# A change to a kernel

A Trainium2 kernel in Tile. Each change is traced through the code before it is run; then its result is given, and at the end why.

## The inputs

From the reference program:

~~~python
D_MODEL = 1024
BATCH = 1
SEQ = 512
DEPTH = 2
CHUNK = 64
Q_BLOCK = 128
HEAD_DIM = 128
N_MIX_HEADS = D_MODEL // HEAD_DIM
MIX_WIDTH = N_MIX_HEADS * HEAD_DIM
A_HEADS = N_MIX_HEADS // 2
B_HEADS = N_MIX_HEADS - A_HEADS
C_HEADS = N_MIX_HEADS // 2
D_HEADS = N_MIX_HEADS - C_HEADS
A_HALF = HEAD_DIM // 2
A_W = A_HEADS * HEAD_DIM
B_W = B_HEADS * HEAD_DIM
C_W = C_HEADS * HEAD_DIM
D_W = D_HEADS * HEAD_DIM
CONV_W = 4
ROPE_THETA = 10000.0
RMS_EPS = 1e-6
PLE_DIM = 256
N_GROUPS = 4
EXPERTS_PER_GROUP = 4
N_EXPERTS = N_GROUPS * EXPERTS_PER_GROUP
TOP_K_IN_GROUP = 2
EXPERT_FF = D_MODEL // 2
EVEN_SPLITS = (A_W, A_W, A_W, B_W, B_W, B_W, B_W, B_HEADS, B_HEADS)
ODD_SPLITS = (C_W, C_W, C_W, C_W, C_HEADS, C_HEADS, D_W, D_W, D_W, D_HEADS)
EVEN_IN = sum(EVEN_SPLITS)
ODD_IN = sum(ODD_SPLITS)
kernel_name = 'hybrid_chunk_causal_trunk'
_first_inputs = setup_inputs
_narrow_inputs = setup_inputs
~~~

The reference program's inputs, by name, type and shape:

~~~text
x: float32 [1, 512, 1024]
p: float32 [2, 1, 512, 256]
norm_mix: float32 [2, 1024]
norm_ffn: float32 [2, 1024]
norm_final: float32 [1024]
ab_w_in: float32 [1, 1024, 3592]
ab_w_out: float32 [1, 1024, 1024]
a_lam_q1: float32 [1, 64]
a_lam_k1: float32 [1, 64]
a_lam_q2: float32 [1, 64]
a_lam_k2: float32 [1, 64]
a_subln: float32 [1, 128]
b_conv: float32 [1, 4, 1024]
b_igate_bias: float32 [1, 4]
b_fgate_bias: float32 [1, 4]
b_norm: float32 [1, 128]
cd_w_in: float32 [1, 1024, 3596]
cd_w_out: float32 [1, 1024, 1024]
c_conv: float32 [1, 4, 1536]
c_a_log: float32 [1, 4]
c_dt_bias: float32 [1, 4]
c_norm: float32 [1, 128]
d_fgate_bias: float32 [1, 4]
moe_w_group: float32 [2, 1024, 4]
moe_b_group: float32 [2, 4]
moe_w_router: float32 [2, 1024, 16]
moe_b_router: float32 [2, 16]
moe_w_gate: float32 [2, 16, 1024, 512]
moe_w_up: float32 [2, 16, 1024, 512]
moe_w_down: float32 [2, 16, 512, 1024]
ple_w_gate: float32 [2, 1024, 1024]
ple_w_proj: float32 [2, 256, 1024]
~~~

## The kernel

This version passes the check below. Parts that the changes do not touch are left out, as marked.

~~~python
import math
from contextlib import ExitStack
import concourse.bass as bass
import concourse.tile as tile
from concourse import mybir
from concourse._compat import with_exitstack
F32 = mybir.dt.float32
F32R = mybir.dt.float32r
BF = mybir.dt.bfloat16
I32 = mybir.dt.int32
AF = mybir.ActivationFunctionType
OP = mybir.AluOpType
AX = mybir.AxisListType
S = 512
DM = 1024
T = 4
KD = 8
NH = 4
HD = 128
NE = 16
FF = 512
EPS = 1e-6
NEG = -1e30
NBLK = 23
C_ID, C_IOTA, C_I16, C_E128, C_ONE, C_PIDX, C_GLOB = 0, 128, 256, 272, 288, 289, 296
C_MT, C_CH, C_LT, C_SEL, C_LOAD = 296, 424, 552, 680, 896
C_MN, C_COS, C_SIN, C_EVEN = 1192, 1704, 2216, 1536
C_BAND, C_MP, C_MS, C_ODD, C_END = 2728, 3624, 3752, 1152, 3880
P_SUB, P_BN, P_CN, P_CB, P_CC, P_GE, P_GO, P_RB, P_END = 0, 1, 2, 3, 35, 83, 86, 89, 91
RB = {'v': 4, 'd': 10, 'c0': 12, 'c1': 12, 'c2': 1}
ODD_ORDER = ["C0", "C1", "V", "D0", "C2", "C3", ("C0", "C1"), "D1", ("D0", "C2"), "D2", "D3", ("C3", "D1", "D2", "D3")]
EVEN_OUT = [(0, 1, 2, 3), (4, 5, 6, 7)]
def _head(name):
    return int(name[1]) + (NH if name[0] == "D" else 0)
def _outs(heads):
    return [("out", nh, heads[i], heads[i + 1]) for nh in range(2) for i in range(0, len(heads), 2)]
def _layer_units(layer):
    if layer == 0:
        u = [("T", 2, k) for k in range(4)] + [("gates", 0)]
        for n in range(NH):
            u += [("F", 0, n), ("F", 1, n)]
        u += [("T", 5, k) for k in range(4)] + [("T", 6, k) for k in range(4)]
        for n in range(NH):
            u += [("F", 3, n), ("F", 4, n)]
        for heads in EVEN_OUT:
            u += _outs(heads)
    else:
        u = [("gates", 1)]
        for o in ODD_ORDER:
            if o == "V":
                u += [("T", 8, k) for k in range(4)]
            elif isinstance(o, tuple):
                u += _outs([_head(n) for n in o])
            else:
                u += [("F", i, int(o[1])) for i in ((0, 1, 2, 3) if o[0] == "C" else (6, 7))]
    if len(u) % 2:
        u += [("pad",)]
    u += [("router", layer), ("p", layer), ("pp", 0), ("pp", 1)]
    for e in range(NE + 1):
        u += [(m, e, k) if e < NE else ("pad",) for m in ("gate", "up") for k in range(4)]
        u += [("down", e - 1, k) if e else ("pad",) for k in range(4)]
    for nh in range(2):
        u += [("pg", nh, k) for k in range(4)]
    return u
UNITS = _layer_units(0) + _layer_units(1)
FIRST = [UNITS.index(("router", l)) // 2 + 2 for l in range(2)]
@with_exitstack
def tile_hybrid_trunk(ctx, tc, x, wst, gains, small, lam, cst, out, stop=None):
    nc = tc.nc
    const = ctx.enter_context(tc.tile_pool(name="const", bufs=1))
    st = ctx.enter_context(tc.tile_pool(name="st", bufs=2))
    psm = ctx.enter_context(tc.tile_pool(name="psm", bufs=4, space=bass.MemoryType.PSUM))
    psw = ctx.enter_context(tc.tile_pool(name="psw", bufs=4, space=bass.MemoryType.PSUM))
    dram = ctx.enter_context(tc.tile_pool(name="dram", bufs=1, space=bass.MemoryType.DRAM))
    mm = nc.tensor.matmul
    act = nc.scalar.activation
    stt = nc.vector.scalar_tensor_tensor
    ts = nc.vector.tensor_scalar
    tt = nc.vector.tensor_tensor
    nc.scalar.preload_act_table_set("natural_log_exp_and_others")
    h = const.tile([128, T, DM], F32, name="h")
    for t in range(T):
        nc.sync.dma_start(out=h[:, t, :], in_=x[t * 128:(t + 1) * 128, :])
    sm = const.tile([128, P_END], F32, name="sm")
    nc.gpsimd.dma_start(out=sm, in_=small)
    cs = const.tile([128, C_GLOB], F32, name="cs")
    nc.gpsimd.dma_start(out=cs, in_=cst[:, :C_GLOB])
    ident = cs[:, C_ID:C_ID + 128]
    iota = cs[:, C_IOTA:C_IOTA + 128]
    epsc = const.tile([128, 1], F32, name="epsc")
    nc.vector.memset(epsc, EPS)
    onesm = const.tile([128, 128], F32, name="onesm")
    nc.vector.memset(onesm, 1.0)
    onesb = const.tile([128, 128], BF, name="onesb")
    nc.vector.memset(onesb, 1.0)
    identb = const.tile([128, 128], BF, name="identb")
    nc.vector.tensor_copy(identb, ident)
    maskc = const.tile([128, 128], BF, name="maskc")
    maskq = const.tile([128, 128], BF, name="maskq")
    ltri = const.tile([128, 128], BF, name="ltri")
    sel = const.tile([36, NH, 128], F32R, name="sel")
    with tc.tile_pool(name="cload", bufs=1) as cl:
        c2 = cl.tile([128, C_LOAD], F32, name="c2")
        nc.gpsimd.dma_start(out=c2, in_=cst[:, C_MT:C_MT + C_LOAD])
        nc.vector.tensor_copy(maskq, c2[:, 0:128])
        nc.vector.tensor_copy(maskc, c2[:, 128:256])
        nc.vector.tensor_copy(ltri, c2[:, 256:384])
        nc.vector.tensor_copy(sel, c2[:36, 384:896].rearrange("p (h c) -> p h c", h=NH))
    class W:
        pos = 0
        raw = None
        pools = None
    def weights(cx, raw, split):
        W.pools = (cx.enter_context(tc.tile_pool(name="rawp", bufs=raw)),
                   cx.enter_context(tc.tile_pool(name="wp", bufs=split)))
    def unit(kind, a=None):
        while UNITS[W.pos][0] == "pad":
            W.pos += 1
        assert UNITS[W.pos][0] == kind, (UNITS[W.pos], kind)
        c, half = divmod(W.pos, 2)
        if half == 0 or W.raw is None:
            W.raw = W.pools[0].tile([128, 2, 1024], F32, name="raw")
            nc.sync.dma_start(out=W.raw, in_=wst[c])
        src = W.raw[:, half, :]
        hi = W.pools[1].tile([128, 1024], F32R, name="whi")
        nc.scalar.copy(hi, src)
        lo = W.pools[1].tile([128, 1024], F32R, name="wlo")
        nc.vector.tensor_sub(lo, src, hi.bitcast(F32))
        W.pos += 1
        if a:
            return (hi.rearrange("p (a b) -> p a b", a=a), lo.rearrange("p (a b) -> p a b", a=a))
        return hi, lo
    def mm3(ps, l, r, start, stop):
        mm(ps, l[0], r[0], start=start, stop=False)
        mm(ps, l[0], r[1], start=False, stop=False)
        mm(ps, l[1], r[0], start=False, stop=stop)
    def norm_tile(pool, t, gbc):
        sq = pool.tile([128, DM], F32, name="nsq")
        ss = st.tile([128, 2], F32, name="nss", bufs=4)
        act(sq, h[:, t, :], AF.Square, accum_out=ss[:, 0:1])
        act(ss[:, 1:2], ss[:, 0:1], AF.Ln, bias=epsc, scale=1.0 / DM)
        act(ss[:, 0:1], ss[:, 1:2], AF.Exp, scale=-0.5)
        xn = pool.tile([128, DM], F32, name="xn")
        stt(xn, h[:, t, :], ss[:, 0:1], gbc, op0=OP.mult, op1=OP.mult)
        return xn
    def to_T(src, t, xt):
        for half in range(2):
            ps = psw.tile([128, 4, 128], F32, name="w")
            for d in range(4):
                k = 4 * half + d
                nc.tensor.transpose(ps[:, d, :], src[:, k * 128:(k + 1) * 128], ident)
            o = (slice(None), slice(4 * half, 4 * half + 4), slice(t * 128, (t + 1) * 128))
            nc.scalar.copy(xt[0][o], ps)
            nc.vector.tensor_sub(xt[1][o], ps, xt[0][o].bitcast(F32))
    def gain_bc(pool, i):
        g = pool.tile([128, DM], F32, name="gbc", bufs=1)
        nc.scalar.dma_start(out=g, in_=gains[i:i + 1, :].to_broadcast([128, DM]))
        return g
    def proj_f(xt, w):
        ps = psm.tile([128, S], F32, name="m")
        for k in range(KD):
            mm3(ps, (w[0][:, k, :], w[1][:, k, :]), (xt[0][:, k, :], xt[1][:, k, :]), k == 0, k == KD - 1)
        return ps
    def proj_t(xt, emit):
        w = [unit("T", 2) for _ in range(4)]
        for t in range(T):
            ps = psm.tile([128, 512], F32, name="m")
            c = slice(t * 128, (t + 1) * 128)
            for k in range(KD):
                wk = w[k // 2]
                mm3(ps, (xt[0][:, k, c], xt[1][:, k, c]), (wk[0][:, k % 2, :], wk[1][:, k % 2, :]), k == 0, k == 7)
            emit(t, ps)
    def values(xt, v):
        def emit(t, ps):
            for n in range(NH):
                nc.scalar.copy(v[n][:, t, :HD], ps[:, n * 128:(n + 1) * 128])
        proj_t(xt, emit)
    def conv_silu(tmp, ps, wcol, o, scale=1.0):
        acc = tmp()
        act(acc, ps, AF.Copy, scale=sm[:, wcol + 3:wcol + 4])
        for j in range(1, 4):
            stt(acc[:, j:], ps[:, :S - j], sm[:, wcol + 3 - j:wcol + 4 - j], acc[:, j:], op0=OP.mult, op1=OP.add)
        e = tmp()
        nc.gpsimd.tensor_scalar(e, acc, -80.0, None, op0=OP.max)
        act(e, e, AF.Exp, scale=-1.0)
        act(e, e, AF.Ln, bias=1.0)
        act(e, e, AF.Exp, scale=-1.0)
        stt(o, acc, scale, e, op0=OP.mult, op1=OP.mult)
    def rows_split(r, rows):
        nc.vector.memset(r.bitcast(F32), 0.0)
        nc.scalar.copy(r[0:4, :], rows)
        nc.vector.tensor_sub(r[32:36, :], rows, r[0:4, :].bitcast(F32))
    def bcast(rows, n, which=None):
        ps = psw.tile([128, S], F32, name="w")
        mm(ps, (sel if which is None else which)[:, n, :], rows, start=True, stop=True)
        return ps
    def log_sigmoid_rows(r4, ps, r0, bias):
        f, a = r4(), r4()
        ts(f, ps[r0:r0 + 4, :], bias, None, op0=OP.add)
        ts(a, f, -1.0, None, op0=OP.mult)
        tt(a, a, f, op=OP.max)
        act(a, a, AF.Exp, scale=-1.0)
        act(a, a, AF.Ln, bias=1.0)
        stt(f, f, 0.0, a, op0=OP.min, op1=OP.subtract)
        return f, a
    def cols_of(c, rows):
        ps = psw.tile([128, T, NH], F32, name="w")
        for t in range(T):
            nc.tensor.transpose(ps[:, t, :], rows[:, t * 128:(t + 1) * 128], ident[:4, :4])
        nc.vector.tensor_copy(c, ps)
    def mean_ln(tmp, src, scale):
        sq = tmp()
        act(sq, src, AF.Square)
        ps = psw.tile([128, S], F32, name="w")
        mm(ps, onesm, sq, start=True, stop=True)
        l = tmp()
        act(l, ps, AF.Ln, bias=epsc, scale=scale)
        return l
    def out_proj(mix):
        m = len(mix)
        w = [unit("out", 2) for _ in range(m)]
        for t in range(T):
            c = slice(t * 128, (t + 1) * 128)
            for nh in range(2):
                ps = psm.tile([128, 512], F32, name="m")
                for j in range(m):
                    x_, w_ = mix[j], w[nh * m // 2 + j // 2]
                    mm3(ps, (x_[0][:, c], x_[1][:, c]), (w_[0][:, j % 2, :], w_[1][:, j % 2, :]), j == 0, j == m - 1)
                r = slice(nh * 512, (nh + 1) * 512)
                tt(h[:, t, r], h[:, t, r], ps, op=OP.add)
    def softmax_block(p, ps, n):
        nm = st.tile([128, 4], F32, name="nm", bufs=6)
        nc.vector.reduce_max(nm[:, 0:1], ps[:, :n], axis=AX.X)
        ts(nm[:, 1:2], nm[:, 0:1], -1.0, None, op0=OP.mult)
        act(p[:, :n], ps[:, :n], AF.Exp, bias=nm[:, 1:2], accum_out=nm[:, 2:3])
        nc.vector.reciprocal(nm[:, 3:4], nm[:, 2:3])
        return p, nm[:, 3:4]
    def put_T(wt, p, i):
        ps = psw.tile([128, 4, 128], F32, name="w")
        for j in range(i + 1):
            nc.tensor.transpose(ps[:, j, :], p[:, j * 128:(j + 1) * 128], ident)
        nc.scalar.copy(wt[:, :i + 1, i * 128:(i + 1) * 128], ps[:, :i + 1, :])
    def put_Tj(wt, p, i):
        ps = psw.tile([128, 4, 128], F32, name="w")
        for j in range(i + 1):
            nc.tensor.transpose(ps[:, j, :], p[:, j * 128:(j + 1) * 128], ident)
        for j in range(i + 1):
            nc.scalar.copy(wt[j][:, i * 128:(i + 1) * 128], ps[:, j, :])
    def pv(v, wt):
        o = psw.tile([128, S], F32, name="w")
        for j in range(T):
            w = wt[j] if isinstance(wt, list) else wt[:, j]
            mm(o[:, j * 128:], v[:, j, :HD], w[:, j * 128:], start=(j == 0), stop=(j == T - 1))
        return o
    def norm_T(pool, gi):
        xt = (pool.tile([128, KD, S], F32R, name="xth"), pool.tile([128, KD, S], F32R, name="xtl"))
        with tc.tile_pool(name="np", bufs=2) as np_:
            g = gain_bc(np_, gi)
            for t in range(T):
                to_T(norm_tile(np_, t, g), t, xt)
        return xt
    def finish(pool, src, bufs=7):
        hi = pool.tile([128, S], F32R, name="mixh", bufs=bufs)
        lo = pool.tile([128, S], F32R, name="mixl", bufs=bufs)
        nc.scalar.copy(hi, src)
        nc.vector.tensor_sub(lo, src, hi.bitcast(F32))
        return hi, lo
    def even_mixer():
        with ExitStack() as cx:
            xp = cx.enter_context(tc.tile_pool(name="xp", bufs=1))
            weights(cx, 2, 5)
            xt = norm_T(xp, 0)
            mp = cx.enter_context(tc.tile_pool(name="mp", bufs=2))
            tmp = lambda: mp.tile([128, S], F32, name="tmp", bufs=8)
            ce = mp.tile([128, C_EVEN], F32, name="ce", bufs=1)
# ... lines 276 to 279 left out
            acol = mp.tile([128, T, NH], F32, name="acol", bufs=1)
            ecol = mp.tile([128, T, NH], F32, name="ecol", bufs=1)
            mrs = mp.tile([36, S], F32R, name="mrs", bufs=1)
            lmb = st.tile([128, 4], F32, name="lmb", bufs=1)
            sgain = st.tile([128, 1], F32, name="sgain", bufs=1)
            nlam = lmb[:, 2:3]
            lm = mp.tile([128, 4, 64], F32, name="lm", bufs=1)
            nc.gpsimd.dma_start(out=lm, in_=lam[None].to_broadcast([128, 4, 64]))
            lmt = mp.tile([128, 2, 64], F32, name="lmt", bufs=1)
# ... lines 289 to 295 left out
            va = [mp.tile([128, T, HD + 1], F32, name="v", bufs=6) for _ in range(NH)]
# ... lines 297 to 314 left out
            for n in range(NH):
                qk = mp.tile([128, 2, S], F32, name="qk")
# ... lines 317 to 319 left out
                sw = mp.tile([128, 2, S], F32, name="sw", bufs=1)
# ... lines 321 to 325 left out
                wt = mp.tile([128, 4, S], F32, name="wt", bufs=1)
                for i in range(T):
                    nk = 128 * (i + 1)
                    pr = []
                    for m in range(2):
                        ps = psw.tile([128, S], F32, name="w")
# ... lines 332 to 335 left out
                    c1 = st.tile([128, 1], F32, name="c1", bufs=4)
                    tt(c1, pr[1][1], nlam, op=OP.mult)
                    ts(pr[1][0][:, :nk], pr[1][0][:, :nk], c1, None, op0=OP.mult)
                    stt(pr[0][0][:, :nk], pr[0][0][:, :nk], pr[0][1], pr[1][0][:, :nk], op0=OP.mult, op1=OP.add)
                    put_T(wt, pr[0][0], i)
# ... lines 341 to 345 left out
            vb = [mp.tile([128, T, HD + 1], F32, name="v", bufs=6) for _ in range(NH)]
# ... lines 347 to 349 left out
            og = mp.tile([128, T, 512], F32, name="og", bufs=1)
# ... lines 351 to 355 left out
            for n in range(NH):
                qk = mp.tile([128, 2, S], F32, name="qk")
# ... lines 358 to 363 left out
                at = mp.tile([128, 4, S], F32, name="wt", bufs=1)
                for j in range(T):
# ... lines 366 to 368 left out
                    ps = psw.tile([128, S], F32, name="w")
                    mm(ps[:, c], k[:, j * 128:(j + 1) * 128], q[:, c], start=True, stop=True)
                    tt(at[:, j, c], at[:, j, c], ps[:, c], op=OP.mult)
                nd = [psw.tile([128, 2, HD + 1], F32, name="w") for _ in range(2)]
# ... lines 373 to 376 left out
                dn = st.tile([128, 2, T], F32, name="dn")
# ... lines 378 to 388 left out
                act(dn[:, 1, :], dn[:, 1, :], AF.Ln, bias=epsc, scale=1.0 / HD)
                act(dn[:, 1, :], dn[:, 1, :], AF.Exp, scale=-0.5)
                for t in range(T):
                    stt(o3[:, t, :], o3[:, t, :], dn[:, 1, t:t + 1], og[:, t, n * 128:(n + 1) * 128],
                        op0=OP.mult, op1=OP.mult)
                ps = psw.tile([128, T, 128], F32, name="w")
                for t in range(T):
                    nc.tensor.transpose(ps[:, t, :], o3[:, t, :], ident)
                ps = ps.rearrange("p t d -> p (t d)")
                hi = mp.tile([128, S], F32R, name="mixh", bufs=7)
                lo = mp.tile([128, S], F32R, name="mixl", bufs=7)
                bn = sm[:, P_BN:P_BN + 1]
                act(hi, ps, AF.Copy, scale=bn)
                stt(lo, ps, bn, hi.bitcast(F32), op0=OP.mult, op1=OP.subtract)
                mixb.append((hi, lo))
            out_proj(mixb)
    def odd_mixer():
        with ExitStack() as cx:
            xp = cx.enter_context(tc.tile_pool(name="xp", bufs=1))
            weights(cx, 2, 4)
            xt = norm_T(xp, 2)
            mp = cx.enter_context(tc.tile_pool(name="mp", bufs=2))
            ring = ["c0"]
            tmp = lambda: mp.tile([128, S], F32, name=ring[0], bufs=RB[ring[0]])
            co = mp.tile([128, C_ODD], F32, name="co", bufs=1)
            nc.gpsimd.dma_start(out=co, in_=cst[:, C_BAND:C_BAND + C_ODD])
            band = lambda i: co[:, 128 * i:128 * i + 128][:, None, :].to_broadcast([128, T, 128])
            mpos = co[:, C_MP - C_BAND:C_MP - C_BAND + 128]
            mstr = co[:, C_MS - C_BAND:C_MS - C_BAND + 128]
            idb = ident[:, None, :].to_broadcast([128, T, 128])
            q3 = lambda a: a.rearrange("p (c i) -> p c i", c=T)
            blk = lambda a, c: a[:, c * 128:(c + 1) * 128]
            bcol = mp.tile([128, T, NH], F32, name="bcol", bufs=1)
            betc = mp.tile([128, T, NH], F32, name="betc", bufs=1)
            ktc = mp.tile([128, T, NH], F32, name="ktc", bufs=1)
            brs = mp.tile([36, S], F32R, name="brs", bufs=1)
            crs = mp.tile([36, S], F32R, name="crs", bufs=1)
            gps = proj_f(xt, unit("gates", 8))
            r4 = lambda: tmp()[0:4, :]
            one4 = cs[0:4, C_ONE:C_ONE + 1].to_broadcast([4, S])
            ea = st.tile([4, 1], F32, name="ea", bufs=1)
            act(ea, sm[0:4, P_GO + 1:P_GO + 2], AF.Exp)
            sp, sa = r4(), r4()
            ts(sp, gps[0:4, :], sm[0:4, P_GO:P_GO + 1], None, op0=OP.add)
            ts(sa, sp, -1.0, None, op0=OP.mult)
            tt(sa, sa, sp, op=OP.max)
            act(sa, sa, AF.Exp, scale=-1.0)
            act(sa, sa, AF.Ln, bias=1.0)
            stt(sp, sp, 0.0, sa, op0=OP.max, op1=OP.add)
            ts(sp, sp, ea, -1.0, op0=OP.mult, op1=OP.mult)
            for c in range(T):
                nc.vector.tensor_tensor_scan(blk(sa, c), blk(one4, c), blk(sp, c), 0.0, op0=OP.mult, op1=OP.add)
            cols_of(bcol, sa)
            rows_split(brs, sa)
            be = r4()
            ts(be, gps[32:36, :], -80.0, None, op0=OP.max)
            act(be, be, AF.Exp, scale=-1.0)
            act(be, be, AF.Ln, bias=1.0)
            act(be, be, AF.Exp, scale=-1.0)
            cols_of(betc, be)
            act(ktc, bcol, AF.Exp)
            tt(ktc, ktc, betc, op=OP.mult)
            lf, fc = log_sigmoid_rows(r4, gps, 64, sm[64:68, P_GO:P_GO + 1])
            nc.vector.tensor_tensor_scan(fc, one4, lf, 0.0, op0=OP.mult, op1=OP.subtract)
            rows_split(crs, fc)
            mix = {}
            def mixer_c(o_, n):
                q, k, v = tmp(), tmp(), tmp()
                conv_silu(tmp, proj_f(xt, unit("F", 8)), P_CC + 4 * n, q)
                conv_silu(tmp, proj_f(xt, unit("F", 8)), P_CC + 4 * (NH + n), k)
                conv_silu(tmp, proj_f(xt, unit("F", 8)), P_CC + 4 * (2 * NH + n), v)
                gc = tmp()
                nc.scalar.copy(gc, proj_f(xt, unit("F", 8)))
                for src, sc in ((q, HD ** -0.5), (k, 1.0)):
                    l = mean_ln(tmp, src, 1.0)
                    act(l, l, AF.Exp, scale=-0.5)
                    stt(src, src, sc, l, op0=OP.mult, op1=OP.mult)
                bb = bcast(brs, n)
                dc = st.tile([128, 2, T], F32, name="dc")
                nc.vector.tensor_copy(dc[:, 0, :], bb[:, 127::128])
                tt(dc[:, 1, :], dc[:, 0, :], bcol[:, :, n], op=OP.subtract)
                act(dc, dc, AF.Exp)
                gn, gt, qd = tmp(), tmp(), tmp()
                for c in range(T):
                    stt(blk(gn, c), blk(bb, c), bcol[:, c, n:n + 1], mstr, op0=OP.subtract, op1=OP.max)
                    stt(blk(gt, c), blk(bb, c), bcol[:, c, n:n + 1], mpos, op0=OP.subtract, op1=OP.min)
                act(qd, bb, AF.Exp)
                act(gn, gn, AF.Exp, scale=-1.0)
                act(gt, gt, AF.Exp)
                tt(qd, qd, q, op=OP.mult)
                col = lambda a: a[:, :, None].to_broadcast([128, T, 128])
                ps = psw.tile([128, T, 128], F32, name="w")
                for c in range(T):
                    nc.tensor.transpose(ps[:, c, :], blk(k, c), ident)
                kt = tmp()
                nc.scalar.copy(q3(kt), ps)
                ps = psw.tile([128, T, 128], F32, name="w")
                for c in range(T):
                    nc.tensor.transpose(ps[:, c, :], blk(v, c), ident)
                vt = tmp()
                nc.scalar.copy(q3(vt), ps)
                ps = psw.tile([128, T, 128], F32, name="w")
                for c in range(T):
                    mm(ps[:, c, :], blk(k, c), blk(k, c), start=True, stop=True)
                for c in range(T):
                    stt(blk(gn, c), ps[:, c, :], betc[:, c, n:n + 1], blk(gn, c), op0=OP.mult, op1=OP.mult)
                ps = psw.tile([128, T, 128], F32, name="w")
                for c in range(T):
                    mm(ps[:, c, :], blk(k, c), blk(q, c), start=True, stop=True)
                tt(q3(gt), q3(gt), ps, op=OP.mult)
                ps = psw.tile([128, T, 128], F32, name="w")
                for c in range(T):
                    nc.tensor.transpose(ps[:, c, :], blk(gn, c), ident)
                at, ti, tv, xs = tmp(), tmp(), tmp(), tmp()
                nc.scalar.copy(q3(at), ps)
                tt(q3(ti), q3(gn), band(0), op=OP.mult)
                tt(q3(ti), q3(ti), idb, op=OP.add)
                ps = psw.tile([128, T, 128], F32, name="w")
                for c in range(T):
                    nc.tensor.transpose(ps[:, c, :], blk(ti, c), ident)
                nc.scalar.copy(q3(tv), ps)
                for i in range(1, 7):
                    ps = psw.tile([128, T, 128], F32, name="w")
                    for c in range(T):
                        mm(ps[:, c, :], blk(at, c), blk(ti, c), start=True, stop=True)
                    tt(q3(xs), ps, band(i), op=OP.mult)
                    if i < 6:
                        ps = psw.tile([128, T, 128], F32, name="w")
                        for c in range(T):
                            mm(ps[:, c, :], blk(tv, c), blk(xs, c), start=True, stop=True)
                        tt(q3(ti), q3(ti), ps, op=OP.add)
                    ps = psw.tile([128, T, 128], F32, name="w")
                    for c in range(T):
                        mm(ps[:, c, :], blk(xs, c), blk(tv, c), start=True, stop=True)
                    tt(q3(tv), q3(tv), ps, op=OP.add)
                u, w, tb = tmp(), tmp(), tmp()
                tt(q3(tb), q3(tv), col(betc[:, :, n]), op=OP.mult)
                ps = psw.tile([128, T, 128], F32, name="w")
                for c in range(T):
                    mm(ps[:, c, :], blk(tb, c), blk(vt, c), start=True, stop=True)
                nc.scalar.copy(q3(u), ps)
                tt(q3(tv), q3(tv), col(ktc[:, :, n]), op=OP.mult)
                ps = psw.tile([128, T, 128], F32, name="w")
                for c in range(T):
                    mm(ps[:, c, :], blk(kt, c), blk(tv, c), start=True, stop=True)
                nc.scalar.copy(q3(w), ps)
                kd = tmp()
                tt(q3(kd), q3(kt), col(dc[:, 1, :]), op=OP.mult)
                o = psw.tile([128, T, 128], F32, name="w")
                sn = None
                for c in range(T):
                    if c:
                        ps = psw.tile([128, 128], F32, name="w")
                        mm(ps, blk(w, c), sn, start=True, stop=True)
                        tt(blk(u, c), blk(u, c), ps, op=OP.subtract)
                        mm(o[:, c, :], sn, blk(qd, c), start=True, stop=False)
                    mm(o[:, c, :], blk(u, c), blk(gt, c), start=(c == 0), stop=True)
                    if c < T - 1:
                        ps = psw.tile([128, 128], F32, name="w")
                        mm(ps, blk(kd, c), blk(u, c), start=True, stop=True)
                        s2 = mp.tile([128, 128], F32, name="state")
                        if c:
                            stt(s2, sn, dc[:, 0, c:c + 1], ps, op0=OP.mult, op1=OP.add)
                        else:
                            nc.vector.tensor_copy(s2, ps)
                        sn = s2
                oo = o.rearrange("p c i -> p (c i)")
                l = mean_ln(tmp, oo, 1.0 / HD)
                e = tmp()
                nc.gpsimd.tensor_scalar(e, gc, -80.0, None, op0=OP.max)
                act(e, e, AF.Exp, scale=-1.0)
                act(e, e, AF.Ln, bias=1.0)
                stt(e, l, 0.5, e, op0=OP.mult, op1=OP.add)
                act(e, e, AF.Exp, scale=-1.0)
                stt(e, oo, sm[:, P_CN:P_CN + 1], e, op0=OP.mult, op1=OP.mult)
                tt(e, e, gc, op=OP.mult)
                mix[o_] = finish(mp, e, 5)
            def mixer_d(o_, n, vd):
                q, k = tmp(), tmp()
                act(q, proj_f(xt, unit("F", 8)), AF.Copy, scale=HD ** -0.5)
                nc.scalar.copy(k, proj_f(xt, unit("F", 8)))
                wt = [tmp() for _ in range(T)]
                for i in range(T):
                    nk = 128 * (i + 1)
                    ps = psw.tile([128, S], F32, name="w")
                    mm(ps[:, :nk], q[:, i * 128:nk], k[:, :nk], start=True, stop=False)
                    mm(ps[:, :nk], sel[:, n, :], crs[:, :nk], start=False, stop=False)
                    mm(ps[:, nk - 128:nk], identb, maskq, start=False, stop=True)
                    p, r = softmax_block(tmp(), ps, nk)
                    ts(p[:, :nk], p[:, :nk], r, None, op0=OP.mult)
                    put_Tj(wt, p, i)
                o = pv(vd[n], wt)
                mix[o_] = finish(mp, o, 5)
            vd = []
            for o in ODD_ORDER:
                ring[0] = {"V": "v", "C0": "c0", "C1": "c1", "C2": "c0", "C3": "c1"}.get(o, "d")
                if o == "V":
                    vd = [q3(tmp()) for _ in range(NH)]
                    values(xt, vd)
                elif isinstance(o, tuple):
                    out_proj([mix.pop(n) for n in o])
                elif o[0] == "C":
                    mixer_c(o, int(o[1]))
                else:
                    mixer_d(o, int(o[1]), vd)
    yrow = dram.tile([NBLK * 128, DM], F32, name="yrow")
    xrow = dram.tile([S, DM], F32, name="xrow")
    def moe(cx, layer):
        kp_ = cx.enter_context(tc.tile_pool(name="kp", bufs=1))
        cw = kp_.tile([128, 2, T], F32, name="cw")
        rowf = kp_.tile([128, 2, T], F32, name="rowf")
        rowi = kp_.tile([128, 2, T], I32, name="rowi")
        exi = kp_.tile([1, 8], I32, name="exi")
        exf = kp_.tile([1, 8], F32, name="exf")
        tokf = kp_.tile([128, NBLK], F32, name="tokf")
        toki = kp_.tile([128, NBLK], I32, name="toki")
        pj = kp_.tile([128, T, DM], F32, name="pj")
        weights(cx, 5, 8)
        with tc.tile_pool(name="ro", bufs=1) as rp:
            xt = (rp.tile([128, KD, S], F32R, name="xth"), rp.tile([128, KD, S], F32R, name="xtl"))
            with tc.tile_pool(name="np", bufs=2) as np_:
                g = gain_bc(np_, 2 * layer + 1)
                for t in range(T):
                    xn = norm_tile(np_, t, g)
                    to_T(xn, t, xt)
                    nc.gpsimd.dma_start(out=xrow[t * 128:(t + 1) * 128, :], in_=xn)
            wr = unit("router", 8)
            ps = psm.tile([128, S], F32, name="m")
            for half in range(2):
                c = slice(half * 256, (half + 1) * 256)
                for k in range(KD):
                    mm3(ps[:, c], (wr[0][:, k, :], wr[1][:, k, :]), (xt[0][:, k, c], xt[1][:, k, c]), k == 0, k == KD - 1)
            rl = rp.tile([20, S], F32, name="rl")
            ts(rl, ps[:20, :], sm[:20, P_RB + layer:P_RB + layer + 1], None, op0=OP.add)
            lp = psw.tile([128, T, 20], F32, name="w")
            for t in range(T):
                nc.tensor.transpose(lp[:, t, :], rl[:, t * 128:(t + 1) * 128], ident[:20, :20])
            lg = rp.tile([128, T, 20], F32, name="lg")
            nc.vector.tensor_copy(lg, lp)
            i16 = cs[:, C_I16:C_I16 + 16][:, None, :].to_broadcast([128, T, 16])
            i4 = cs[:, C_I16:C_I16 + 4][:, None, :].to_broadcast([128, T, 4])
            def first_max(v, w, ii, name):
                m = rp.tile([128, T], F32, name=name + "m")
                nc.vector.reduce_max(m, v, axis=AX.X)
                b = lambda a: a[:, :, None].to_broadcast([128, T, w])
                o = rp.tile([128, T, w], F32, name=name + "o")
                tt(o, v, b(m), op=OP.is_equal)
                tt(o, o, ii, op=OP.mult)
                f = rp.tile([128, T], F32, name=name + "f")
                nc.vector.tensor_reduce(f, o, axis=AX.X, op=OP.min)
                tt(o, ii, b(f), op=OP.is_equal)
                return m, o
            gm, go = first_max(lg[:, :, 0:4], 4, i4, "g")
            b4 = lambda a: a[:, :, None].to_broadcast([128, T, 4])
            pen = rp.tile([128, T, 4], F32, name="pen")
            ts(pen, go, -NEG, NEG, op0=OP.mult, op1=OP.add)
            ev = rp.tile([128, T, NE], F32, name="ev")
            for gq in range(4):
                tt(ev[:, :, 4 * gq:4 * gq + 4], lg[:, :, 4 + 4 * gq:8 + 4 * gq], b4(pen[:, :, gq]), op=OP.add)
            m1, o1 = first_max(ev, NE, i16, "a")
            ev2 = rp.tile([128, T, NE], F32, name="ev2")
            stt(ev2, o1, 3 * NEG, ev, op0=OP.mult, op1=OP.add)
            m2, o2 = first_max(ev2, NE, i16, "b")
            ob = rp.tile([128, T, NE], BF, name="ob")
            tt(ob, o1, o2, op=OP.add)
            pp = psw.tile([128, T + 1, NE], F32, name="w")
            for t in range(T):
                for j in range(t):
                    mm(pp[:, t, :], onesb, ob[:, j, :], start=(j == 0), stop=False)
                mm(pp[:, t, :], ltri, ob[:, t, :], start=(t == 0), stop=True)
            for j in range(T):
                mm(pp[:, T, :], onesb, ob[:, j, :], start=(j == 0), stop=(j == T - 1))
            pos = rp.tile([128, T + 1, NE], F32, name="pos")
            nc.vector.tensor_copy(pos, pp)
            ext = rp.tile([128, 2, NE], F32, name="ext")
            cnt = pos[:, T, :]
            ts(ext[:, 0, :], cnt, 128.0, None, op0=OP.is_gt)
            stt(ext[:, 0, :], cnt, 256.0, ext[:, 0, :], op0=OP.is_gt, op1=OP.add)
            stt(ext[:, 0, :], cnt, 384.0, ext[:, 0, :], op0=OP.is_gt, op1=OP.add)
            nc.vector.tensor_tensor_scan(ext[:, 1, :], cs[:, C_ONE:C_ONE + 1].to_broadcast([128, NE]),
                                         ext[:, 0, :], 0.0, op0=OP.mult, op1=OP.add)
            e128 = cs[:, C_E128:C_E128 + NE]
            rb = rp.tile([128, NE], F32, name="rb")
            tt(rb, ext[:, 1, :], ext[:, 0, :], op=OP.subtract)
            ts(rb, rb, 128.0, 15.0 * 128.0, op0=OP.mult, op1=OP.add)
            tt(rb, rb, e128, op=OP.subtract)
            b16 = lambda a: a[:, None, :].to_broadcast([128, T, NE])
            rw = rp.tile([128, 2, T, NE], F32, name="rw")
            p4 = pos[:, :T, :]
            ts(rw[:, 1], p4, 128.0, None, op0=OP.is_ge)
            tt(rw[:, 0], rw[:, 1], b16(rb), op=OP.mult)
            tt(rw[:, 0], rw[:, 0], p4, op=OP.add)
            tt(rw[:, 0], rw[:, 0], b16(e128), op=OP.add)
            stt(rw[:, 1], p4, 256.0, rw[:, 1], op0=OP.is_ge, op1=OP.add)
            stt(rw[:, 1], p4, 384.0, rw[:, 1], op0=OP.is_ge, op1=OP.add)
            stt(rw[:, 1], rw[:, 1], -128.0, p4, op0=OP.mult, op1=OP.add)
            slot = rp.tile([128, 2, T], F32, name="slot")
            blkn = rp.tile([128, 2, T], F32, name="blkn")
            om = rp.tile([128, 2, T, NE], F32, name="om")
            for j, o in enumerate((o1, o2)):
                tt(om[:, 0], o, rw[:, 0], op=OP.mult)
                nc.vector.reduce_sum(rowf[:, j, :], om[:, 0], axis=AX.X)
                tt(om[:, 1], o, rw[:, 1], op=OP.mult)
                nc.vector.reduce_sum(slot[:, j, :], om[:, 1], axis=AX.X)
            nc.vector.tensor_copy(rowi, rowf)
            tt(blkn, rowf, slot, op=OP.subtract)
            ts(blkn, blkn, 1.0 / 128.0, None, op0=OP.mult)
            wh = rp.tile([128, 2 * T, 128], BF, name="wh")
            wb = rp.tile([128, 2 * T, 2, NBLK], BF, name="wb")
            eqb = rp.tile([128, 2 * T, NBLK], F32, name="eqb")
            tt(eqb, cs[:, C_IOTA:C_IOTA + NBLK][:, None, :].to_broadcast([128, 2 * T, NBLK]),
               blkn.rearrange("p a b -> p (a b)")[:, :, None].to_broadcast([128, 2 * T, NBLK]), op=OP.is_equal)
            ts(wb[:, :, 0, :], eqb, cs[:, C_PIDX:C_PIDX + 1], None, op0=OP.mult)
            tp = psw.tile([128, NBLK], F32, name="w")
            for i in range(2 * T):
                j, t = divmod(i, T)
                ts(wb[:, i, 1, :], eqb[:, i, :], 128.0 * t, None, op0=OP.mult)
                ts(wh[:, i, :], iota, slot[:, j, t:t + 1], None, op0=OP.is_equal)
                for m in range(2):
                    mm(tp, wh[:, i, :], wb[:, i, m, :], start=(i + m == 0), stop=(i + m == 2 * T))
            nc.vector.tensor_copy(toki, tp)
            nc.vector.tensor_copy(tokf, tp)
            pt = rp.tile([128, T, 4], F32, name="pt")
            tt(pt, lg[:, :, 0:4], b4(gm), op=OP.subtract)
            act(pt, pt, AF.Exp)
            ptop = rp.tile([128, T], F32, name="ptop")
            nc.vector.reduce_sum(ptop, pt, axis=AX.X)
            nc.vector.reciprocal(ptop, ptop)
            ee = rp.tile([128, T], F32, name="ee")
            tt(ee, m2, m1, op=OP.subtract)
            act(ee, ee, AF.Exp)
            er = rp.tile([128, T], F32, name="er")
            ts(er, ee, 1.0, None, op0=OP.add)
            nc.vector.reciprocal(er, er)
            tt(cw[:, 0, :], er, ptop, op=OP.mult)
            tt(cw[:, 1, :], cw[:, 0, :], ee, op=OP.mult)
            xe = rp.tile([1, 8, NE], F32, name="xe")
            tt(xe, cs[0:1, C_IOTA:C_IOTA + 8][:, :, None].to_broadcast([1, 8, NE]),
               ext[0:1, 1:2, :].to_broadcast([1, 8, NE]), op=OP.is_ge)
            nc.vector.reduce_sum(exf, xe, axis=AX.X)
            nc.vector.tensor_copy(exf[:, 7:8], ext[0:1, 1, NE - 1:NE])
            nc.vector.tensor_copy(exi, exf)
            pw = unit("p", 2)
            w = [unit("pp", 2) for _ in range(2)]
            for t in range(T):
                c = slice(t * 128, (t + 1) * 128)
                for nh in range(2):
                    ps = psm.tile([128, 512], F32, name="m")
                    for j in range(2):
                        mm3(ps, (pw[0][:, j, c], pw[1][:, j, c]), (w[nh][0][:, j, :], w[nh][1][:, j, :]), j == 0, j == 1)
                    nc.scalar.copy(pj[:, t, nh * 512:(nh + 1) * 512], ps)
        with tc.tile_pool(name="wk", bufs=2) as wk:
            def gather(idx):
                xg = wk.tile([128, DM], F32, name="xg", bufs=3)
                nc.gpsimd.indirect_dma_start(out=xg, out_offset=None, in_=xrow,
                                             in_offset=bass.IndirectOffsetOnAxis(ap=idx, axis=0))
                return xg
            def turned(xg, emit):
                for half in range(2):
                    ps = psw.tile([128, 4, 128], F32, name="w")
                    for d in range(4):
                        k = 4 * half + d
                        nc.tensor.transpose(ps[:, d, :], xg[:, k * 128:(k + 1) * 128], ident)
                    emit(slice(4 * half, 4 * half + 4), ps)
            def split_x(xg):
                eh = wk.tile([128, KD, 128], F32R, name="eh")
                el = wk.tile([128, KD, 128], F32R, name="el")
                def emit(k, ps):
                    nc.scalar.copy(eh[:, k, :], ps)
                    nc.vector.tensor_sub(el[:, k, :], ps, eh[:, k, :].bitcast(F32))
                turned(xg, emit)
                return eh, el
            def swiglu(g, u):
                s = wk.tile([128, FF], F32, name="sg")
                ts(s, g, -80.0, None, op0=OP.max)
                act(s, s, AF.Exp, scale=-1.0)
                act(s, s, AF.Ln, bias=1.0)
                act(s, s, AF.Exp, scale=-1.0)
                tt(s, s, g, op=OP.mult)
                tt(s, s, u, op=OP.mult)
                ps = psw.tile([128, 4, 128], F32, name="w")
                for f in range(4):
                    nc.tensor.transpose(ps[:, f, :], s[:, f * 128:(f + 1) * 128], ident)
                return ps
            xg = [gather(toki[:, e:e + 1]) for e in range(2)]
            xs = [split_x(xg[0])]
            hs = None
            for e in range(NE + 1):
                if e < NE:
                    if e + 2 < NE:
                        xg.append(gather(toki[:, e + 2:e + 3]))
# ... lines 780 to 782 left out
                    for m in ("gate", "up"):
                        ps = psm.tile([128, FF], F32, name="m")
# ... lines 785 to 791 left out
                    hh = wk.tile([128, 4, 128], F32R, name="hh")
                    hl = wk.tile([128, 4, 128], F32R, name="hl")
# ... lines 794 to 796 left out
                if e:
                    yp = [psm.tile([128, 512], F32, name="m") for _ in range(2)]
# ... lines 799 to 803 left out
                    y = wk.tile([128, DM], F32, name="y", bufs=3)
# ... lines 805 to 809 left out
            cnt = st.tile([128, 1], F32, name="cnt", bufs=1)
            nc.vector.memset(cnt, 0.0)
            with tc.For_i(0, nx, 1) as xi:
                eq = wk.tile([128, NBLK], F32, name="eq", bufs=1)
                ef = wk.tile([128, 1], F32, name="ef", bufs=1)
                ei = wk.tile([1, 1], I32, name="ei", bufs=1)
                ti = wk.tile([128, 1], I32, name="ti", bufs=1)
# ... lines 817 to 824 left out
                for c in (0, 1, 2, 3, 10, 11):
                    r = W.pools[0].tile([128, 2, 1024], F32, name="raw")
                    nc.sync.dma_start(out=r, in_=wst[bass.ds(ex * 6 + (FIRST[layer] + c), 1)].rearrange("o p a b -> (o p) a b"))
                    wraw.append(r)
                xt_ = wk.tile([128, KD, 128], F32, name="xgt", bufs=1)
                turned(gather(ti), lambda k, ps: nc.vector.tensor_copy(xt_[:, k, :], ps))
                gu = []
                for m in range(2):
                    ps = psm.tile([128, FF], F32, name="m")
# ... lines 834 to 838 left out
                ht = wk.tile([128, 4, 128], F32, name="sg")
                nc.vector.tensor_copy(ht, ps)
                y = wk.tile([128, DM], F32, name="y", bufs=3)
                for nh in range(2):
                    ps = psm.tile([128, 512], F32, name="m")
# ... lines 844 to 850 left out
    def ple(cx, cw, rowi, pj):
        mp = cx.enter_context(tc.tile_pool(name="pl", bufs=1))
        xt = (mp.tile([128, KD, S], F32R, name="xth"), mp.tile([128, KD, S], F32R, name="xtl"))
        for t in range(T):
            for j in range(2):
                yg = mp.tile([128, DM], F32, name="yg", bufs=4)
# ... lines 857 to 861 left out
        for nh in range(2):
            w = [unit("pg", 2) for _ in range(4)]
            for t in range(T):
                ps = psm.tile([128, 512], F32, name="m")
# ... lines 866 to 869 left out
                s = mp.tile([128, 512], F32, name="sg", bufs=3)
# ... lines 871 to 877 left out
    def finish_h():
        for t in range(T):
            nc.sync.dma_start(out=out[t * 128:(t + 1) * 128, :], in_=h[:, t, :])
    for layer in range(2):
        (odd_mixer if layer else even_mixer)()
        if layer == 0:
            with tc.tile_pool(name="zp", bufs=1) as zp:
                zt = zp.tile([128, DM], F32, name="zt")
# ... lines 886 to 895 left out
    with tc.tile_pool(name="np", bufs=2) as np_:
# ... lines 897 to 994 left out
_NAMES = ["x", "wst", "gains", "small", "lam", "cst"]
def kernel(**inputs):
# ... lines 997 to 1004 left out
    for name in _NAMES:
        a = _np.ascontiguousarray(packed[name])
        arrays[f"in_{name}_dram"] = a
        args.append(nc.dram_tensor(f"in_{name}_dram", a.shape, _mybir.dt.from_np(a.dtype), kind="ExternalInput").ap())
    args.append(nc.dram_tensor("out_0_dram", (S, DM), F32, kind="ExternalOutput").ap())
# ... lines 1010 to 1014 left out
~~~

## The check

Each version is built for the chip and then run in the instruction-level simulator with its race detector on. The run must end, and the outputs must be finite and agree with the reference within bounds. A version can fail by a data race, a semaphore race, a deadlock, NaN or inf, wrong values, a read of memory that it has not written, or a refusal by the build. The simulator fills memory that was never written with NaN and refuses most reads of bytes that still belong to an earlier tile. Tile gives a tile its slot at its first write; tiles of one tag take their slots in the order in which the code first writes them, while other ready work may be reordered; a deadlock over slots is found when the kernel is built.

## Change 1, to the kernel above

~~~diff
--- before.py
+++ after.py
@@ -27,7 +27,7 @@
 C_MN, C_COS, C_SIN, C_EVEN = 1192, 1704, 2216, 1536
 C_BAND, C_MP, C_MS, C_ODD, C_END = 2728, 3624, 3752, 1152, 3880
 P_SUB, P_BN, P_CN, P_CB, P_CC, P_GE, P_GO, P_RB, P_END = 0, 1, 2, 3, 35, 83, 86, 89, 91
-RB = {'v': 4, 'd': 10, 'c0': 12, 'c1': 12, 'c2': 1}
+RB = {'v': 4, 'd': 6, 'c0': 9, 'c1': 9, 'c2': 9}
 ODD_ORDER = ["C0", "C1", "V", "D0", "C2", "C3", ("C0", "C1"), "D1", ("D0", "C2"), "D2", "D3", ("C3", "D1", "D2", "D3")]
 EVEN_OUT = [(0, 1, 2, 3), (4, 5, 6, 7)]
 def _head(name):
@@ -581,7 +581,7 @@
                 mix[o_] = finish(mp, o, 5)
             vd = []
             for o in ODD_ORDER:
-                ring[0] = {"V": "v", "C0": "c0", "C1": "c1", "C2": "c0", "C3": "c1"}.get(o, "d")
+                ring[0] = {"V": "v", "C0": "c0", "C1": "c1", "C2": "c2", "C3": "c0"}.get(o, "d")
                 if o == "V":
                     vd = [q3(tmp()) for _ in range(NH)]
                     values(xt, vd)
~~~

### Trace

1. Hunk 1 changes `RB`: tag `d` goes from 10 to 6 slots, `c0` and `c1` from 12 to 9, `c2` from 1 to 9, and `v` stays at 4. Each slot is a `[128, 512]` F32 tile of pool `mp` in `odd_mixer`. Hunk 2 changes the ring choice: C2 moves from `c0` to `c2`, and C3 from `c1` to `c0`. No PSUM tag, shape or operand changes.

2. Space. A slot is 2,048 bytes per partition. Before, the tags in use were 4+10+12+12 = 38 slots, 76 KiB (`c2` was never requested). After, they are 4+6+9+9+9 = 37 slots, 74 KiB. The pool shrinks by 2 KiB, so SBUF closes.

3. Does a slot return in strict rotation, or whenever any tile is dead? In `mixer_c`, first writes run: acc, e, q, acc, e, k, acc, e, v, gc (10th), sq, l, sq, l, gn, gt, qd, kt, vt, at, ti, tv (22nd). With 12 rotating slots tv would need gc's slot, yet `tt(e, e, gc, op=OP.mult)` reads gc at the very end. The passing kernel would then lock, so any released slot serves, and the test is the live count.

4. The live count for `c0/c1/c2`, first part. During `conv_silu` for v: q, k, acc, e, v = 5. With gc: q, k, v, gc = 4. Inside `mean_ln`, sq and l make 6. After gn, gt, qd: 7. With kt: 8. With vt: 9 even with v still counted, although v's transposes precede `nc.scalar.copy(q3(vt), ps)`.

5. Middle part. The two score products are the last reads of k and q, leaving gc, gn, gt, qd, kt, vt = 6. Then at = 7 and ti = 8. `tt(q3(ti), q3(gn), band(0), op=OP.mult)` is gn's last read, after its transposes. So tv brings gc, gt, qd, kt, vt, at, ti, tv = 8, and xs makes 9. Could xs be stuck? It needs a ninth slot, and gn's has been released by instructions that do not depend on xs. Rounds i = 1, 3 and 6 allocate nothing.

6. Last part. After round 6, at, ti and xs are dead: gc, gt, qd, kt, vt, tv = 6. The write order is tb (7), u (8), then w with tb and vt dead (7), then kd with tv dead (7). Sequence sq, l, e follows `o`, whose products were the last reads of gt, qd, u; w and kd are also done, so at most gc, sq, l, e = 4. The peak is 9 of 9, with no excess.

7. The prelude writes sp, sa, be, f, a in `c0`: five tiles, well inside 9. C3 follows C0 in `c0`; all of C0's tiles end with `finish(mp, e, 5)`, which waits on nothing from C3. C2 has its own ring.

8. Ring `d` with 6. First writes: q, k, p0, wt0, p1, wt1, p2, wt2, p3, wt3, because `put_Tj` writes wt[j] first at i = j. At i = 0: q, k, p0, wt0 = 4. At i = 1: q, k, wt0, p1, wt1 = 5. At i = 2: q, k, wt0, wt1, p2, wt2 = 6 at most. At i = 3, p2 has been released by its transposes, so p3 is the sixth. Does wt3 find a slot? The i = 3 score product is the last read of q and k and comes before p3's Exp, so wt3 holds with wt0, wt1, wt2, p3 = 5.

9. Could a later head take a slot that earlier work needs? First writes in one tag keep code order, so D1's q cannot precede D0's wt3. Next, `psm` and `psw`: a waiting projection may hold a PSUM tile, but those tags also keep code order and their use, unchanged, already fits in the passing kernel, so the oldest unfinished instruction always finds its slot.

10. `mixh`/`mixl` with 5: C0, C1, D0, C2, C3 are five, then `("C0", "C1")` pops two. That order is unaltered. `ring[0]` is read at each `tmp()` call, and all three names are keys of `RB`.

11. Values: no arithmetic moves. Each tile's read area is written first: wt[j] is read from column j*128, and columns from there on are written at i ≥ j. Slot reuse waits are generated by Tile.

12. Weighing. The riskiest new allocations are xs as the ninth of nine, closed by the `ti` product that ends gn, and wt3 in `d`, closed by the i = 3 score product that ends q and k. Nothing found exceeds its ring; the forecast is a pass, with a residual risk of a build-time slot deadlock.

Verdict before the run: it passes the check (chance of passing: 88 in 100).

### Result

The version passed the check.

## Why change 1 passed

A near version deadlocked:

~~~text
DeadlockException: Deadlock detected!
Tile c0_6505 (needed by I-6520, InstTensorTensor from kernel.py::514) is waiting for a slot of tag 'c0' (without tag= or offset=, a tile's tag is its name) of pool 'mp' (bufs=8); all of that tag's slots are held by c0_6398, c0_6454, c0_6455, c0_6473, c0_6480, c0_6502, c0_6503, c0_6504.
Tile raw_8523 (needed by I-8524, InstDMACopy from kernel.py::123) is waiting for a slot of tag 'raw' (without tag= or offset=, a tile's tag is its name) of pool 'rawp' (bufs=2); all of that tag's slots are held by raw_8304, raw_8421.
[cut]
~~~

From that version to this one:

~~~diff
--- before.py
+++ after.py
@@ -28,5 +28,5 @@
 C_BAND, C_MP, C_MS, C_ODD, C_END = 2728, 3624, 3752, 1152, 3880
 P_SUB, P_BN, P_CN, P_CB, P_CC, P_GE, P_GO, P_RB, P_END = 0, 1, 2, 3, 35, 83, 86, 89, 91
-RB = {'v': 4, 'd': 10, 'c0': 8, 'c1': 8, 'c2': 8}
+RB = {'v': 4, 'd': 6, 'c0': 9, 'c1': 9, 'c2': 9}
 ODD_ORDER = ["C0", "C1", "V", "D0", "C2", "C3", ("C0", "C1"), "D1", ("D0", "C2"), "D2", "D3", ("C3", "D1", "D2", "D3")]
 EVEN_OUT = [(0, 1, 2, 3), (4, 5, 6, 7)]
~~~

The tightest place is the doubling loop of `mixer_c`. When `xs` is first written by `tt(q3(xs), ps, band(i), op=OP.mult)`, gc, gt, qd, kt, vt, at, ti and tv are all still to be read, so `xs` needs a ninth slot. `RB` gives `c0`, `c1` and `c2` nine each. `gn` need not be a tenth, because `tt(q3(ti), q3(gn), band(0), op=OP.mult)` is its last read and stands before the loop.

The near version has 8 instead of 9 in those three counts; its only other difference is `d` at 10 instead of 6, a larger ring that has no part in the wait on `c0`. Its message has `c0_6505`, needed by a TensorTensor, waiting while eight tiles hold `c0`. Three consecutive ids, c0_6502 to c0_6504, fit at, ti and tv from `at, ti, tv, xs = tmp(), tmp(), tmp(), tmp()`, which makes c0_6505 `xs`. All eight are read after that write: at, ti and tv by later products, and gc, gt, qd, kt and vt further on. None can be released, so the build stops. The wait on `raw` is likely downstream.

The rule comes from the code and the message: a tag needs as many slots as tiles live at once. Ring `d` with six also holds: even with p2 still counted at wt2's write it has q, k, wt0, wt1, p2, wt2.

On a chip. No chip run of this version is shown, and a pass in the simulator leaves that open.

The trace in hindsight. The forecast was right. Step 5 decided it: it counts gc, gt, qd, kt, vt, at, ti, tv as eight and `xs` as the ninth, and the near version's message shows eight holders and a ninth waiting. One sentence of step 5 is false: "Rounds i = 1, 3 and 6 allocate nothing" does not hold for round i = 1, which contains the first write of `xs` and so takes its slot. That is the ninth slot the step had already counted, so the count stands. The recount agrees for the 38 and 37 slots (76 and 74 KiB), the 22nd first write in step 3, and the five `mixh` tiles. Step 9's claim that the oldest unfinished instruction always finds its PSUM slot was argued generally, not counted; the pass settles that the build finds no slot cycle. No step rested on left-out lines.

To carry over. When a change cuts the `bufs` of a shared tag, list at each first write of that tag the earlier tiles still to be used by the writing instruction itself or by instructions that wait for that write, by data or by the tag's order; the largest such list, the new tile included, must fit the count.
